# A change to a kernel

A Trainium2 kernel in Tile. Each change is traced through the code before it is run; then its result is given, and at the end why.

## The inputs

From the reference program:

~~~python
D_MODEL = 2048
BATCH = 1
SEQ = 256
DEPTH = 1
LRU_WIDTH = D_MODEL
LRU_HEADS = 16
LRU_HEAD_DIM = LRU_WIDTH // LRU_HEADS
CONV_W = 4
LRU_C = 8.0
HEAD_DIM = 128
N_Q_HEADS = 16
N_KV_HEADS = 4
GQA_GROUP = N_Q_HEADS // N_KV_HEADS
WINDOW = 128
ATTN_WIDTH = N_Q_HEADS * HEAD_DIM
KV_WIDTH = N_KV_HEADS * HEAD_DIM
N_BRANCHES = 2
C_IN = 2 * LRU_WIDTH + ATTN_WIDTH + 2 * KV_WIDTH + N_BRANCHES * D_MODEL
SPLITS = tuple(np.cumsum([LRU_WIDTH, LRU_WIDTH, ATTN_WIDTH, KV_WIDTH, KV_WIDTH]).tolist())
FFN_HIDDEN = int(math.ceil(8 * D_MODEL / 3 / 256) * 256)
N_MOD = 6
EPS = 1e-6
kernel_name = "hybrid_rglru_swa_sink_adaln_block"
_drawn_inputs = setup_inputs
def setup_inputs(seed: int = 0) -> dict:
    key = jax.random.key(seed)
    ks = jax.random.split(key, 24)
    f32 = jnp.float32
    def nrm(k, shape, scale):
        return jax.random.normal(k, shape, f32) * scale
    a0 = jax.random.uniform(ks[11], (DEPTH, LRU_WIDTH), f32, 0.9, 0.999)
    p0 = a0 ** (1.0 / LRU_C)
    lru_lambda = jnp.log(p0) - jnp.log1p(-p0)
    return {
        "x": nrm(ks[0], (BATCH, SEQ, D_MODEL), 1.0),
        "c": nrm(ks[1], (BATCH, D_MODEL), 1.0),
        "ada_w": nrm(ks[2], (DEPTH, D_MODEL, N_MOD * D_MODEL), D_MODEL ** -0.5),
        "ada_b": nrm(ks[3], (DEPTH, N_MOD * D_MODEL), 0.01),
        "norm1_g": 1.0 + nrm(ks[4], (DEPTH, D_MODEL), 0.02),
        "w_in": nrm(ks[5], (DEPTH, D_MODEL, C_IN), D_MODEL ** -0.5),
        "b_in": nrm(ks[6], (DEPTH, C_IN), 0.01),
        "conv_w": nrm(ks[7], (DEPTH, CONV_W, LRU_WIDTH), CONV_W ** -0.5),
        "conv_b": nrm(ks[8], (DEPTH, LRU_WIDTH), 0.01),
        "lru_wa": nrm(ks[9], (DEPTH, LRU_HEADS, LRU_HEAD_DIM, LRU_HEAD_DIM), LRU_HEAD_DIM ** -0.5),
        "lru_ba": nrm(ks[10], (DEPTH, LRU_WIDTH), 0.01),
        "lru_wx": nrm(ks[12], (DEPTH, LRU_HEADS, LRU_HEAD_DIM, LRU_HEAD_DIM), LRU_HEAD_DIM ** -0.5),
        "lru_bx": nrm(ks[13], (DEPTH, LRU_WIDTH), 0.01),
        "lru_lambda": lru_lambda,
        "sinks": nrm(ks[14], (DEPTH, N_Q_HEADS), 0.5),
        "w_lru_out": nrm(ks[15], (DEPTH, LRU_WIDTH, D_MODEL), LRU_WIDTH ** -0.5),
        "w_attn_out": nrm(ks[16], (DEPTH, ATTN_WIDTH, D_MODEL), ATTN_WIDTH ** -0.5),
        "w_o": nrm(ks[17], (DEPTH, D_MODEL, D_MODEL), D_MODEL ** -0.5),
        "norm2_g": 1.0 + nrm(ks[18], (DEPTH, D_MODEL), 0.02),
        "w_ffn_in": nrm(ks[19], (DEPTH, D_MODEL, 2 * FFN_HIDDEN), D_MODEL ** -0.5),
        "w_ffn_out": nrm(ks[20], (DEPTH, FFN_HIDDEN, D_MODEL), FFN_HIDDEN ** -0.5),
        "final_g": 1.0 + nrm(ks[21], (D_MODEL,), 0.02),
    }
def setup_inputs(seed=0):
    import zlib
    import numpy as np
    out = dict(_drawn_inputs(seed))
    spreads = {}
    factors = {'ada_b': 2.782,
     'norm1_g': 4.259,
     'b_in': 4.816,
     'conv_b': 5.821,
     'lru_ba': 40.35,
     'lru_bx': 27.97,
     'sinks': 7.97,
     'norm2_g': 4.583,
     'final_g': 7.701}
    for name, (base, spread) in spreads.items():
        noise = np.random.default_rng([zlib.crc32(name.encode()), seed]).standard_normal(out[name].shape)
        drawn = base * np.exp(spread * noise) if base else spread * noise
        out[name] = __import__('jax').numpy.asarray(drawn.astype(out[name].dtype))
    for name, factor in factors.items():
        out[name] = (out[name] * factor).astype(out[name].dtype)
    return out
~~~

## The kernel

This version passes the check below. Parts that the changes do not touch are left out, as marked.

~~~python
import math
from bisect import bisect_left
from contextlib import ExitStack
import concourse.bass as bass
import concourse.tile as tile
from concourse import mybir
from concourse.masks import make_identity
from concourse._compat import with_exitstack
F32 = mybir.dt.float32
F32R = mybir.dt.float32r
AF = mybir.ActivationFunctionType
ALU = mybir.AluOpType
AX = mybir.AxisListType
PSUM = bass.MemoryType.PSUM
P = 128
D = 2048
S = 256
NK = D // P
HID = 5632
NH = HID // P
EPS = 1e-6
NEG = -1.0e30
QK = 128 ** -0.5
CH = 1024
V_C, V_N1, V_N2 = 0, 16, 32
V_BIN = 48
V_CW = V_BIN + 88
V_CB = V_CW + 64
V_BA, V_BX, V_LAM = V_CB + 16, V_CB + 32, V_CB + 48
V_ADA = V_CB + 64
V_SINK = V_ADA + 96
NV = V_SINK + 16
SL_U, SL_LG, SL_Q, SL_K, SL_V, SL_GL, SL_GA = 0, 4, 8, 12, 13, 14, 18
ADA_T = (0, 1, 2, 3, 4, 5)
AHEAD, N_HI, N_LO, N_ADA, N_B4 = 6, 4, 3, 2, 25
N_H, N_C = 8, 2
N_K = 1
N_WARM = (6, 15, 5)
N_WARM_2 = (2, 5)
N_PIECES, N_F, K_FIRST = 3, 4, 2
H_0 = 2.0
H_US = 0.07
AHEAD_T = 2.5
SLACK = (2.5, 3.0, 4.0, 2.0, 1.5)
HOLD = 4
LATE = 1.0
LOW = 1.0
T_START = (31.0, 33.0)
N_MADE, N_HOLD = 5, 4
T_SUM = (27.0, 18.5)
FETCHES = ((-3, 0, "g2"), (-1, 0, 0), (1, 0, 1)), ((-11, 1, "g2"), (-9, 1, 0), (-7, 1, 1), (-3, 1, "fg"))
SEVEN = tuple(range(2, 36, 4))
SEVEN_1 = (4, 6, 10, 12)
SEVEN_O = (0, 2, 4, 6)
def _order(text):
    order = []
    for word in text.split():
        ks, kind = word[1:].split("."), word[0]
        order += [
            (int(k), n) for k in ks
            for n in {"7": ("u", "v"), "u": ("u",), "v": ("v",), "b": (0, 1), "l": (0,), "r": (1,)}[kind]
        ]
    return order
ORDER_O = _order("b0.8 72.4.6 b10.12.14"), _order("l8.10 70 l12 72.4 l14.6 r8.10.12.14.6")
SLAB_G = 4
ORDER_1 = _order("l0.2 r0.2 b6.8.10.12 74 b14"), _order("b0.2 74.6 b8 710.12 b14")
TURNS = "PP" + "uPvPP" + "uPvuPvP" * 4 + "P" + "PPPPPPPP", "PP" + "uPvPP" + "uPvuPvP" * 4 + "P"
EARLY = NH - 2 * N_HOLD
N_SPARE = 5
T_PE, T_DVE, T_ACT, T_DMA = 2.724 / 1024, 1.13 / 1024, 0.95 / 1024, 1.46 / 1024
@with_exitstack
def hybrid_layer(
    ctx: ExitStack, tc, vecs, x_t, x_r, ada_k, ada_t, w_in, bv_row, bm_row, lru_w, w_lru, w_att, w_o,
    w_f1, w_f2a, w_f2d, w_f2b, w_f2c, fg_row, out,
):
    nc = tc.nc
    ctx.enter_context(tc.manual_schedule())
    const = ctx.enter_context(tc.tile_pool(name="const", bufs=1))
    wp = ctx.enter_context(tc.tile_pool(name="wp", bufs=1))
    bp = ctx.enter_context(tc.tile_pool(name="bp", bufs=N_B4 + N_H + N_ADA + N_C))
    sp = ctx.enter_context(tc.tile_pool(name="sp", bufs=2))
    ps = ctx.enter_context(tc.tile_pool(name="ps", bufs=8, space=PSUM))
    dp = ctx.enter_context(tc.tile_pool(name="dp", bufs=1, space=bass.MemoryType.DRAM))
    used = {"b4": 0, "m": 0}
    room = {"b4": N_B4 - 1, "m": 4}
    def free(b4=0, m=0):
        used["b4"] -= b4
        used["m"] -= m
    def b4(name, dt=F32, shape=(4, S)):
        used["b4"] += 1
        return bp.tile([P, *shape], dt, tag="b4", name=name)
    def h_tiles(name):
        ts = [bp.tile([P, 2, 2, S], F32R, tag="b4", name=f"{name}{i}") for i in range(N_H)]
        return [[ts[kt // 2][:, kt % 2, i, :] for i in range(2)] for kt in range(NK)]
    def sum_bank(name):
        return ps.tile([P, 512], F32, tag="bank", name=name)
    def wtile(name):
        return ps.tile([P, 2, S], F32, tag="bank", name=name)
    def mtile(name):
        used["m"] += 1
        return sum_bank(name)
    def f32(ap):
        return ap.bitcast(F32)
    def rows(t):
        return slice(t * P, (t + 1) * P)
    def early_root():
        nc.scalar.activation(sp.tile([P, 1], F32, tag="st", name="early"), eps_t, AF.Sqrt)
    vec = const.tile([P, NV], F32, name="vec")
    nc.sync.dma_start(vec, vecs)
    def load_x(name):
        ts = []
        for q in range(4):
            t = b4(f"{name}{q}")
            nc.sync.dma_start(t, x_t[:, 4 * q:4 * q + 4, :])
            ts.append(t)
        return ts
# ... lines 117 to 120 left out
    ones = const.tile([P, P], F32, name="ones")
    nc.vector.memset(ones, 1.0)
    eps_t = const.tile([P, 1], F32, name="eps_t")
    nc.vector.memset(eps_t, EPS)
    ident = const.tile([P, P], F32, name="ident")
    make_identity(nc, ident)
    def keep_warm(n, of_w=False):
        warm = in_rows_of(wtile("warm")) if of_w else mtile("warm")
        for _ in range(n):
            nc.tensor.matmul(warm[:, 0:P], lhsT=ones, rhs=ones, start=True, stop=True)
        free(m=0 if of_w else 1)
    keep_warm(N_WARM[0])
    cact = const.tile([P, NK], F32, name="cact")
    nc.scalar.activation(cact, vec[:, V_C:V_C + NK], AF.Silu)
    early_root()
    crow = [bp.tile([P, CH], F32, tag="b4", name=f"crow{j}") for j in range(N_C)]
    def crow_of(i):
        return crow[i // 2][:, i % 2 * 512:(i % 2 + 1) * 512]
# ... lines 139 to 147 left out
    def squares(q):
        for h in ((slice(0, 4),) if q < 3 else (slice(0, 2), slice(2, 4))):
            nc.scalar.activation(sqx[q][:, h, :], xT[q][:, h, :], AF.Square)
        a = sqx[q]
        for n in (2, 1):
            nc.vector.tensor_tensor(a[:, 0:n, :], a[:, 0:n, :], a[:, n:2 * n, :], op=ALU.add)
        if q in (1, 2):
            nc.vector.tensor_tensor(a[:, 0, :], a[:, 0, :], sqx[q - 1][:, 0, :], op=ALU.add)
    def c_rows(a, b):
        for i in range(a, b):
            nc.vector.tensor_copy(crow_of(i), c_ps[i])
            free(m=1)
# ... lines 160 to 168 left out
    def sum_first(a, b):
        for k in range(a, b):
            nc.tensor.matmul(
                sc_ps, lhsT=cact[:, k:k + 1].broadcast_to([P, P]), rhs=first[k // 8][:, k % 8, :],
                start=k == 0, stop=k == NK - 1,
            )
    clock = {"pe": 0.0, "dve": 0.0, "act": 0.0, "dma": 0.0, "more": 0.0, "slack": SLACK[0]}
    def charge(dve=0.0, act=0.0):
        clock["dve"] = max(clock["dve"], clock["pe"]) + dve
        clock["act"] = max(clock["act"], clock["pe"]) + act
    def on_pe(t):
        clock["more"] += t
    def load_time(cols):
        clock["dma"] = max(clock["dma"], clock["pe"]) + cols * T_DMA
        return clock["dma"] + 2
    posts = []
    streams = []
    sides = []
    def run_posts():
        for g in list(posts):
            try:
                charge(*next(g))
            except StopIteration:
                posts.remove(g)
    class Side:
        def __init__(self, gen, most=1):
            self.gen, self.most = gen, most
            self.cost = next(gen)
        def fits(self):
            c = self.cost
            return all(n == 0 or used[k] + n <= room[k] for k, n in zip(("b4", "m"), c[2:4])) and (len(c) < 5 or c[4]())
        def advance(self, force=False):
            if self.cost is None or not (force or self.fits()):
                return False
            charge(*self.cost[:2])
            self.cost = next(self.gen, None)
            return True
        def finish_to(self, there):
            while not there():
                assert self.advance(True)
        def finish(self, meanwhile):
            while self.cost is not None:
                if not self.advance():
                    clock["pe"] += 1
                    meanwhile()
    def run_sides(end):
        for s in sides:
            for _ in range(s.most):
                if s.cost is None:
                    break
                if max(clock["dve"], clock["pe"]) + s.cost[0] > end + clock["slack"]:
                    if s.fits():
                        return
                    break
                if max(clock["act"], clock["pe"]) + s.cost[1] > end + clock["slack"] or not s.advance():
                    break
    class Item:
        def __init__(self, src, cols, mm, post=None, keep=False, weight=1, used=None, before=()):
            self.src, self.cols, self.mm, self.post, self.keep, self.weight = src, cols, mm, post, keep, weight
            self.used, self.before = slice(*(used or (0, cols))), list(before)
            self.sums = None
    items = []
    live = {}
    at = {"fill": 0, "add": 0, "load": 0, "made": 0, "hi": 0, "lo": 0}
    def do_sum(j):
        def do(i):
            if items[i].sums is not None:
                items[i].sums[j]()
                load_time(CH)
        return do
    def do_load(i):
        src, cols = items[i].src, items[i].cols
        if callable(src):
            live[i] = [None, None, None, 0.0]
            return
        raw = wp.tile([P, CH], F32, tag="raw", name=f"raw{i}", bufs=AHEAD - 1)
        cs = items[i].used
        nc.sync.dma_start(raw[:, cs], src)
        live[i] = [raw, None, None, load_time(cs.stop - cs.start)]
    def do_made(i):
        src = items[i].src
        if callable(src):
            clock["dve"] = max(clock["dve"], live[i - 1][3])
            live[i][0], t = src(i)
            charge(t, 0)
            live[i][3] = clock["dve"]
    def do_hi(i):
        cs, keep = items[i].used, items[i].keep
        if keep:
            hi = b4(f"hi{i}", F32R, (CH,))
        else:
            hi = wp.tile([P, CH], F32R, tag="hi", name=f"hi{i}", bufs=N_HI)
        nc.scalar.copy(hi[:, cs], live[i][0][:, cs])
        clock["act"] = max(clock["act"], live[i][3])
        charge(0, (cs.stop - cs.start) * T_ACT)
        live[i][1], live[i][3] = hi, clock["act"]
    def do_lo(i):
        cs, keep = items[i].used, items[i].keep
        if keep:
            lo = b4(f"lo{i}", F32R, (CH,))
        else:
            lo = wp.tile([P, CH], F32R, tag="lo", name=f"lo{i}", bufs=N_LO)
        raw, hi = live[i][0], live[i][1]
        nc.vector.tensor_tensor(lo[:, cs], raw[:, cs], f32(hi[:, cs]), op=ALU.subtract)
        clock["dve"] = max(clock["dve"], live[i][3])
        charge((cs.stop - cs.start) * T_DVE, 0)
        live[i][2], live[i][3] = lo, clock["dve"]
    made = []
    def upto(what, fn, n):
        while at[what] < min(n, len(items)):
            fn(at[what])
            at[what] += 1
    starts = []
    def within(i, t):
        while len(starts) < len(items):
            last = items[len(starts) - 1]
            starts.append(starts[-1] + last.cols * T_PE * last.weight if starts else 0.0)
        return bisect_left(starts, starts[i] + t)
    def step(i):
        it = items[i]
        if not items[min(i + N_LO, len(items)) - 1].keep:
            run_posts()
        upto("load", do_load, i + AHEAD)
        upto("made", do_made, i + N_MADE)
        upto("hi", do_hi, i + N_HI)
        upto("lo", do_lo, i + N_LO)
        while made:
            made.pop()()
        if items[min(i + N_LO, len(items)) - 1].keep:
            run_posts()
        upto("fill", do_sum(0), within(i, T_SUM[0]))
        upto("add", do_sum(1), within(i, T_SUM[1]))
        for stage in it.before:
            charge(*stage())
        for h in streams:
            h.fetch()
        _, hi, lo, t = live.pop(i)
# ... lines 306 to 309 left out
        clock["pe"], clock["more"] = end + clock["more"], 0.0
        if it.post is not None:
            posts.append(it.post())
    def in_rows_of(bank):
        return bank.rearrange("p j n -> p (j n)")
    def mm3s(jobs):
        for ps, (ah, al), (rh, _), start, _ in jobs:
            nc.tensor.matmul(ps, lhsT=ah, rhs=rh, start=start, stop=False, skip_group_check=True)
            nc.tensor.matmul(ps, lhsT=al, rhs=rh, start=False, stop=False, skip_group_check=True)
        for ps, (ah, _), (_, rl), _, stop in jobs:
            nc.tensor.matmul(ps, lhsT=ah, rhs=rl, start=False, stop=stop, skip_group_check=True)
    def add_slab(slab, name, act, k0, k1, post, before=None, late=0):
        banks = []
        def products(a, b):
            def go(hi, lo):
                if a == k0 + late and before is not None:
                    before()
                if a == k0:
                    banks.extend(wtile(f"{name}_{k0}_{i}") for i in range(2))
                jobs = []
                for t in range(2):
                    for kt in range(a, b):
                        acts = [x[:, rows(t)] for x in act(kt)]
                        w = [x[:, (kt - a) * 512:(kt - a + 1) * 512] for x in (hi, lo)]
                        jobs.append((in_rows_of(banks[t]), acts, w, kt == k0, kt == k1 - 1))
                if b < k1:
                    mm3s(jobs)
                    return
                for t in range(2):
                    mm3s(jobs[t * (b - a):(t + 1) * (b - a)])
            return go
        for a in range(k0, k1, 2):
            b = min(a + 2, k1)
            items.append(Item(
                slab[:, a * 512:b * 512], (b - a) * 512, products(a, b), (lambda: post(banks)) if b == k1 else None,
            ))
    SUMS = 4
    FIRST, SECOND = ("p", "00", "01"), (*"qru", "10")
    def seven(loads, block, by_k, act, bank, first_of, last_of, post=None):
        got, quad = {}, []
        where = {(k, n): (k, n * 512) if by_k else (n, k * 512) for k in range(2) for n in range(2)}
        def products(*jobs):
            def go(hi, lo):
                todo = []
                for a, c0, to in jobs:
                    w = [h[:, c0:c0 + 512] for h in (hi, lo)]
                    todo.append((bank(to), act(a), w, first_of(to), last_of(to)))
                mm3s(todo)
            return go
        def fill():
            x = got["x"] = bp.tile([P, CH], F32, tag="b4", name="wx")
            for j in range(2):
                nc.gpsimd.dma_start(x[:, j * 512:(j + 1) * 512], block(0, 1))
        def add():
            for j in range(2):
                nc.gpsimd.dma_start(got["x"][:, j * 512:(j + 1) * 512], block(j, j), accum_op=ALU.add)
        def first(i):
            return got["x"], 0
        def second(i):
            def raw(*kn):
                l, c0 = where[kn]
                return live[quad[l].at][0][:, c0:c0 + 512]
            y = bp.tile([P, CH], F32, tag="b4", name="wy")
            nc.vector.tensor_tensor(y[:, 0:512], got["x"][:, 0:512], raw(1, 1), op=ALU.add)
            r10 = raw(1, 0)
            made.append(lambda: nc.vector.tensor_tensor(y[:, 512:], y[:, 0:512], r10, op=ALU.add))
            return y, 1.2
# ... lines 377 to 388 left out
    def put(half):
        for it in half:
            it.at = len(items)
            items.append(it)
    def sums_of(to, a11, a12, a21, a22):
        s1, s2, s3, s4 = (to[:, i, :] for i in range(SUMS))
        nc.vector.tensor_tensor(s1, a21, a22, op=ALU.subtract)
        nc.vector.tensor_tensor(s3, a11, a21, op=ALU.subtract)
        nc.vector.tensor_tensor(s2, s1, a11, op=ALU.subtract)
        nc.vector.tensor_tensor(s4, a12, s2, op=ALU.add)
    def add_quads(name, slabs, order, parts, sums, folded, ends):
        banks, v, halves_of = {}, [], {}
        touched = [
# ... lines 402 to 404 left out
        def bank(to):
            if to not in banks:
                banks[to] = sum_bank(f"{name}{to}")
            return banks[to]
        def first_of(to):
            new = to not in begun
            begun.add(to)
            return new
        def is_last(i):
            return lambda to: not any(to in t for t in touched[i + 1:])
# ... lines 415 to 429 left out
        def act(k):
            def of_a(a):
                if a > 2:
                    return [sums(k)[:, h, a - 3, :] for h in range(2)]
                return [h[:, rows(a // 2)] for h in parts(k + (a > 0))]
            return of_a
# ... lines 436 to 469 left out
    modc = const.tile([P, 6, NK], F32, name="modc")
    class Halves:
        def __init__(self, srcs):
            self.srcs, self.got, self.n, self.own = srcs, [], 0, 0
            self.spare, self.limit, self.ahead = lambda: False, len(srcs), AHEAD_T
        def fetch(self):
            while self.n < min(len(self.srcs), self.limit) and clock["dma"] < clock["pe"] + self.ahead:
                if self.own < N_ADA:
                    t = bp.tile([P, CH], F32, tag="b4", name=f"aw{self.n}")
# ... lines 479 to 488 left out
        def here(self):
            return bool(self.got) and self.got[0][2] < clock["pe"] + LATE
        def take(self):
            t, kind, _ = self.got.pop(0)
            if kind == "own":
                self.own -= 1
            else:
                free(b4=1)
            return t
# ... lines 498 to 520 left out
    def hact(kt):
        while kt not in h_done:
            if not hmod.advance() and not ada.advance():
                clock["pe"] += 1
                halves.fetch()
        return h[kt]
    normed = set()
    h_done = set()
    def x_norm(kt, n):
        x = xT[kt // 4][:, kt % 4:kt % 4 + n, :]
        nc.vector.tensor_tensor(x, x, rx.unsqueeze(1).broadcast_to([P, n, S]), op=ALU.mult)
        normed.update(range(kt, kt + n))
    hx = {}
    def h_f32(kt):
        tj = hx[kt] = sp.tile([P, S], F32, tag="t2", name=f"hx{kt}")
        nc.scalar.activation(
            tj, xT[kt // 4][:, kt % 4, :], AF.Identity, bias=modc[:, 0, kt:kt + 1], scale=modc[:, 1, kt:kt + 1],
        )
    def h_low(kt):
        nc.vector.tensor_tensor(h[kt][1], hx[kt], f32(h[kt][0]), op=ALU.subtract)
        h_done.add(kt)
# ... lines 542 to 562 left out
        free(b4=4)
        make_mask()
    START = [s + g for g in range(4) for s in (SL_U, SL_LG)] + [SL_K, SL_V] + list(range(SL_Q, SL_Q + 4))
    ready = set()
    acc, ga = {}, {}
    def start_post(i, s, last):
        def post(banks):
            if i == 0:
                acc[s] = b4(f"acc{s}")
            a = acc[s].rearrange("p (t a) n -> p t (a n)", t=2)
            for t in range(2):
                if i > 0 or s == SL_V:
                    nc.vector.tensor_tensor(a[:, t, :], in_rows_of(banks[t]), a[:, t, :] if i else bvb[0], op=ALU.add)
                else:
                    nc.scalar.copy(a[:, t, :], in_rows_of(banks[t]))
            yield (1.4, 0) if i > 0 or s == SL_V else (0, 1.3)
            if i == 0 and s == SL_V:
                free(b4=1)
            if not last:
                return
            if s != SL_V:
                if s not in START[-4:]:
                    yield 0, 0
                for j in range(4):
                    for t in range(2):
                        nc.tensor.transpose(banks[j // 2][:, j % 2, rows(t)], a[:, t, j * P:(j + 1) * P], ident)
                on_pe(0.87)
                for j in range(4):
                    v = V_BIN + 4 * s + j
                    nc.scalar.activation(acc[s][:, j, :], banks[j // 2][:, j % 2, :], AF.Identity, bias=vec[:, v:v + 1])
                yield 0, 1.7
            ready.add(s)
        return post
    def piece_ready(i):
        def before():
            if i == N_PIECES - 1:
                sides[:0] = mix
                halves.spare = lambda: False
                clock["slack"] = SLACK[2]
        return before
    def slower():
        clock["slack"] = SLACK[4]
        return 0, 0
    def faster():
        clock["slack"] = SLACK[2]
        return 0, 0
    bvb = []
    def load_bias():
        bvb.append(b4("bvb", F32, (512,)))
        nc.sync.dma_start(bvb[0], bv_row.partition_broadcast(P))
    class First:
        def __init__(self, slabs):
            self.slabs, self.w, self.banks = slabs, {}, []
        def load(self, kt):
            for n, s in enumerate(self.slabs):
                if n % 2 == 0:
                    t = b4(f"wf{kt}{n}", F32, (2, 512))
                self.w[kt, n] = t[:, n % 2, :]
                nc.sync.dma_start(t[:, n % 2, :], w_in[s][:, kt * 512:(kt + 1) * 512])
        def products(self, kt, n):
# ... lines 623 to 632 left out
            if n % 2:
                free(b4=1)
        def post(self, n):
            for _ in start_post(0, self.slabs[n], False)(self.banks[n]):
                pass
            if n > 1:
                free(m=2)
# ... lines 640 to 654 left out
    for i in range(N_PIECES):
        for n in range(N_F if i == 0 else 0, len(START)):
            s, k0, k1 = START[n], ends[i][n], ends[i + 1][n]
            add_slab(
                w_in[s], f"wi{s}", hact, k0, k1, start_post(i, s, k0 < NK == k1),
                piece_ready(i) if s == START[0] else load_bias if (i, s) == (0, SL_K) else None,
            )
            if (i, n) == (N_PIECES - 1, len(START) - 4):
                items[-1].before.append(slower)
    items[-1].before.append(faster)
    gate_d = {m: dp.tile([NK, P], F32, name=f"gate_d{m}") for m in (2, 5)}
    def ada_to(*ms):
        while not {(m, kt) for m in ms for kt in range(NK)} <= cols_done:
            if not ada.advance():
                clock["pe"] += 1
                halves.fetch()
    def gate_rows(m):
        ada_to(m)
        ps = mtile(f"g{m}_ps")
        nc.tensor.transpose(ps[0:NK, 0:P], modc[:, m, :], ident)
        row = sp.tile([P, S], F32, tag="t2", name=f"g{m}_row")
        nc.scalar.copy(row[0:NK, 0:P], ps[0:NK, 0:P])
        free(m=1)
        nc.gpsimd.dma_start(gate_d[m], row[0:NK, 0:P])
    def gate_half(m, h):
        return gate_d[m][8 * h:8 * h + 8, :].rearrange("k p -> (k p)").partition_broadcast(P)
    nsp = const.tile([P, NK], F32, name="nsp")
    psp = const.tile([P, NK], F32, name="psp")
    def decay(_):
        lam = vec[:, V_LAM:V_LAM + NK]
        e_ = sp.tile([P, NK], F32, tag="sm", name="e_")
        z_ = sp.tile([P, NK], F32, tag="sm2", name="z_")
        w_ = sp.tile([P, NK], F32, tag="sm3", name="w_")
# ... lines 688 to 711 left out
    def lru(g):
# ... lines 713 to 717 left out
        def cw(k, j):
            c = V_CW + 16 * k + 4 * g + j
            return vec[:, c:c + 1]
# ... lines 721 to 734 left out
        waiting = []
        def sigmoids():
            for ps, dst, i, vb in waiting:
                for j in range(2):
                    h = 4 * g + 2 * i + j
                    nc.scalar.activation(dst[:, 2 * i + j, :], ps[:, j, :], AF.Sigmoid, bias=vec[:, vb + h:vb + h + 1])
            waiting.clear()
            free(m=2)
# ... lines 743 to 755 left out
        free(b4=1)
# ... lines 757 to 781 left out
        free(b4=5)
        yield 0, 0
        yield 0, 1
        yh, yl = b4(f"yh{g}", F32R), b4(f"yl{g}", F32R)
        nc.scalar.copy(yh, uc)
        yield 1.13, 0
        nc.vector.tensor_tensor(yl, uc, f32(yh), op=ALU.subtract)
        free(b4=1)
        y_hi[g], y_lo[g] = yh, yl
    masks = []
    def make_mask():
        mask = sp.tile([P, 256], F32, tag="rx", name="mask", bufs=1)
        masks.append(mask)
        nc.vector.memset(mask, 0.0)
        nc.gpsimd.affine_select(
            out=mask[:, 0:P], in_=mask[:, 0:P], compare_op=ALU.is_gt, fill=NEG, base=0,
            pattern=[[1, P]], channel_multiplier=-1,
        )
        nc.gpsimd.affine_select(
            out=mask[:, P:256], in_=mask[:, P:256], compare_op=ALU.is_ge, fill=NEG, base=0,
            pattern=[[-1, P]], channel_multiplier=1,
        )
    at_hi, at_lo = {}, {}
    def attention(g):
        yield 0, 0, 3, 0, lambda: len(y_hi) == 4
        qT, kT = acc[SL_Q + g], acc[SL_K]
        vt = acc[SL_V].rearrange("p (t a) n -> p t (a n)", t=2)
        oh, ol = b4(f"oh{g}", F32R), b4(f"ol{g}", F32R)
        sink = vec[:, V_SINK + 4 * g:V_SINK + 4 * g + 4]
        for blk in range(2):
# ... lines 812 to 835 left out
            mx = sp.tile([P, 4], F32, tag="mx", name=f"mx{g}{blk}")
            nm = sp.tile([P, 4], F32, tag="nm", name=f"nm{g}{blk}")
            den = sp.tile([P, 4], F32, tag="den", name=f"den{g}{blk}")
            es = sp.tile([P, 4], F32, tag="es", name=f"es{g}{blk}")
# ... lines 840 to 842 left out
            nc.vector.tensor_scalar(nm, mx, -1.0, None, op0=ALU.mult)
            nc.vector.tensor_tensor(es, sink, mx, op=ALU.subtract)
            yield 0, 2.0 + 0.5 * blk
            nc.scalar.activation(es, es, AF.Exp)
# ... lines 847 to 863 left out
            for kb in range(blk + 1):
                pT = sp.tile([P, 512], F32, tag="t2", name=f"pT{g}{blk}{kb}")
                nc.scalar.copy(pT, pts[kb])
                pTs.append(pT)
            free(m=blk + 1)
# ... lines 869 to 875 left out
            yield 0, 0.55
            nc.scalar.copy(oh[:, :, dst], pov)
            yield 0.6, 0
            nc.vector.tensor_tensor(ol[:, :, dst], pov, f32(oh[:, :, dst]), op=ALU.subtract)
            free(m=1)
        free(b4=2)
        at_hi[g], at_lo[g] = oh, ol
    def mixers(todo):
        for f, g in todo:
            yield from f(g)
    gl, m_hi, m_lo, m_sum = {}, {}, {}, {}
    bias = {}
    def load_gate_bias(s):
        def before():
            bias[s] = sp.tile([P, 512], F32, tag="bm", name=f"bm{s}", bufs=1)
            nc.sync.dma_start(bias[s], bm_row[(s - SL_GL) * 512:(s - SL_GL + 1) * 512].partition_broadcast(P))
        return before
    def gate_post(s, i, to):
        def post(banks):
            dst, b = b4(f"gate{s}", F32, (2, 512)), bias.pop(s)
            for t in range(2):
                nc.vector.tensor_tensor(dst[:, t, :], in_rows_of(banks[t]), b, op=ALU.add)
            yield 1.4, 0
            nc.scalar.activation(dst, dst, AF.Sigmoid)
            to[i] = dst
            yield 0, 1.1
        return post
    def gated(banks, g):
        for t in range(2):
            nc.vector.tensor_tensor(g[:, t, :], in_rows_of(banks[t]), g[:, t, :], op=ALU.mult)
    def lru_post(s):
        def post(banks):
            clock["slack"] = SLACK[1]
            if s == 3:
                free(b4=8)
                halves.spare = lambda: len(halves.got) - halves.own < N_SPARE and not h2 and (
                    len(at_lo) == 4 or used["b4"] + 4 <= room["b4"]
                )
            gated(banks, gl[s])
            yield 1.4, 0
        return post
    def turned(rows_, name):
        pts = [mtile(f"{name}{i}").rearrange("p (j n) -> p j n", n=S) for i in range(2)]
        for j in range(4):
            for t in range(2):
                nc.tensor.transpose(pts[j // 2][:, j % 2, rows(t)], rows_[:, t, j * P:(j + 1) * P], ident)
        on_pe(0.87)
        return pts
    def parts_of(pts, hi, lo):
        for i in range(2):
            nc.scalar.copy(hi[:, 2 * i:2 * i + 2, :], pts[i])
        yield 0, 1.2
        for i in range(2):
            nc.vector.tensor_tensor(lo[:, 2 * i:2 * i + 2, :], pts[i], f32(hi[:, 2 * i:2 * i + 2, :]), op=ALU.subtract)
        free(m=2)
        yield 1.4, 0
    def att_post(s):
        def post(banks):
            gated(banks, ga[s])
            yield 1.4, 0
            nc.vector.tensor_tensor(ga[s], ga[s], gl[s], op=ALU.add)
            yield 1.13, 0
            yield 0, 0
            pts = turned(ga[s], f"mt{s}")
            yield 0, 0
            mh, ml = b4(f"mh{s}", F32R), b4(f"ml{s}", F32R)
            for i in range(2):
                nc.scalar.copy(mh[:, 2 * i:2 * i + 2, :], pts[i])
            fs = {}
            for j in range(2):
                if 4 * s + 2 * j in SEVEN_O:
                    x = fs[j] = b4(f"ms{s}{j}", F32, (8, P))
                    nc.scalar.copy(x[:, 0:2, :], pts[j][:, :, 0:P])
                    nc.scalar.copy(x[:, 2, :], pts[j][:, 1, P:])
            yield 0, 1.2 + 0.7 * len(fs)
            for i in range(2):
                nc.vector.tensor_tensor(
                    ml[:, 2 * i:2 * i + 2, :], pts[i], f32(mh[:, 2 * i:2 * i + 2, :]), op=ALU.subtract
                )
            yield 1.4, 0
            for j, x in fs.items():
                sums_of(x[:, 3:7, :], x[:, 0, :], x[:, 1, :], pts[j][:, 0, P:], x[:, 2, :])
                yield 0.9, 0
            free(m=2)
            m_hi[s], m_lo[s] = mh, ml
            free(b4=2)
            for j, x in fs.items():
                m = m_sum[4 * s + 2 * j] = b4(f"mp{s}{j}", F32R, (2, SUMS, P))
                nc.scalar.copy(m[:, 0], x[:, 3:7, :])
                yield 0, 0.6
                nc.vector.tensor_tensor(m[:, 1], x[:, 3:7, :], f32(m[:, 0]), op=ALU.subtract)
                free(b4=1)
                yield 0.6, 0
        return post
    def force(g):
        return any([m.advance() for m in mix])
    def of(his, los, until=None):
        def act(kt):
            g = kt // 4
            while until is not None and g not in los:
                assert until(g), (used, [x.cost for x in mix])
            while until is None and g not in los:
                run_posts()
            return his[kt // 4][:, kt % 4, :], los[kt // 4][:, kt % 4, :]
        return act
    for i in range(4):
        add_slab(w_in[SL_GL + i], f"wgl{i}", hact, 0, NK, gate_post(SL_GL + i, i, gl), load_gate_bias(SL_GL + i), 4)
    yact = of(y_hi, y_lo, lambda g: force(g))
    aact = of(at_hi, at_lo, lambda g: force(g))
    for s in range(4):
        add_slab(w_lru[s], f"wl{s}", yact, 0, NK, lru_post(s))
    for i in range(4):
        add_slab(w_in[SL_GA + i], f"wga{i}", hact, 0, NK, gate_post(SL_GA + i, i, ga), load_gate_bias(SL_GA + i), 4)
    g1 = []
    def first_gate():
        gate_rows(2)
        for h in range(2):
            g1.append(b4(f"g1{h}", F32, (CH,)))
            nc.gpsimd.dma_start(g1[h], gate_half(2, h))
    for s in range(4):
        add_slab(w_att[s], f"wa{s}", aact, 0, NK, att_post(s), first_gate if s == 3 else None)
    x1d = dp.tile([S, D], F32, name="x1d")
    xr, x1T, pts = [], {}, {}
    ss2 = const.tile([P, 2, 4], F32, name="ss2")
    def load_rows(s):
        def before():
            xr.append(b4(f"xr{s}", F32, (2, 512)))
            nc.sync.dma_start(xr[s], x_r[:, s * 512:(s + 1) * 512].rearrange("(t p) n -> p t n", p=P))
            if s == 3:
                ada_to(3, 4)
            return 0, 0
        return before
    def keep_rows(s):
        nc.sync.dma_start(x1d[:, s * 512:(s + 1) * 512].rearrange("(t p) n -> p t n", p=P), xr[s])
    def g1_of(s):
        return g1[s // 2][:, s % 2 * 512:(s % 2 + 1) * 512]
    def o_post(s):
        def post(banks, v):
            if s == 3:
                second_norm([banks["01"], banks["11"]])
                return
            clock["slack"] = SLACK[3]
            if s == 2:
                early_root()
            y = b4(f"yo{s}", F32, (2, 512))
            own = [banks[f"{t}{s % 2}"] for t in range(2)]
            if s == 2:
                for t in range(2):
                    nc.vector.tensor_tensor(v[0][:, t, :], own[t], v[0][:, t, :], op=ALU.add)
                yield 1.2, 0
                nc.vector.tensor_tensor(y, v[0], over_rows(s), op=ALU.mult)
                yield 1.13, 0
                free(b4=1)
            else:
                for t in range(2):
                    nc.vector.tensor_tensor(y[:, t, :], own[t], g1_of(s), op=ALU.mult)
                yield 1.2, 0
                yield 0, 0
            nc.vector.tensor_tensor(xr[s], xr[s], y, op=ALU.add)
            yield 1.13, 0
            if s < 2:
                yield 0, 0
                yield 0, 0
            for t in range(2):
                nc.scalar.activation(y[:, t, :], xr[s][:, t, :], AF.Square, accum_out=ss2[:, t, s:s + 1])
            assert s == 2 or f"fold{s}" in ready
            keep_rows(s)
            free(b4=1)
            yield 0, 1.6
        return post
    def over_rows(s):
        return g1_of(s).unsqueeze(1).broadcast_to([P, 2, 512])
    def folded(*slabs):
        def fold(v):
            for s in slabs:
                x = v[s % 2]
                nc.vector.tensor_tensor(x, x, over_rows(s), op=ALU.mult)
                yield 1.13, 0
                nc.vector.tensor_tensor(xr[s], xr[s], x, op=ALU.add)
                ready.add(f"fold{s}")
                free(b4=1)
                yield 1.13, 0
        return fold
    mact = of(m_hi, m_lo)
    def msum(k):
        while k not in m_sum:
            run_posts()
        return m_sum[k]
    for i, fold in enumerate((folded(0, 1), folded(3))):
        start = len(items)
        last = [[k for k, n in ORDER_O[i] if n == j][-1] for j in range(2)]
        add_quads(
            f"wo{i}", [w_o[2 * i], w_o[2 * i + 1]], ORDER_O[i], mact, msum, fold,
            {(last[j], j): o_post(2 * i + j) for j in range(2)},
        )
        for j in range(2):
            items[start + 2 + j].before.append(load_rows(2 * i + j))
    def hold_sides():
        clock["slack"] = -1e9
        return 0, 0
    items[-HOLD].before.append(hold_sides)
    def turn(p, of_w=False):
        pt = wtile(f"pt{p}") if of_w else mtile(f"pt{p}").rearrange("p (j n) -> p j n", n=S)
        for j in range(2):
            for t in range(2):
                c = (2 * p + j) % 4 * P
                nc.tensor.transpose(pt[:, j, rows(t)], xr[p // 2][:, t, c:c + P], ident)
        pts[p] = (pt, 0 if of_w else 1)
    def turned_copy(p, eng):
        pt, m = pts.pop(p)
        x1T[p] = b4(f"x1T{p}", F32, (2, S))
        eng(x1T[p], pt)
        free(m=m)
    h2, h_sum = {}, {}
    def second_norm(banks):
# ... lines 1091 to 1096 left out
        for t in range(2):
# ... lines 1098 to 1100 left out
            if t == 0:
                turned_copy(0, nc.scalar.copy)
        keep_rows(3)
        turn(4, True)
        sr = sp.tile([P, 2], F32, tag="rc", name="sr")
# ... lines 1106 to 1111 left out
        r2, diag = b4("r2")[:, 0, :], y[:, 0, 0:S]
        nc.vector.tensor_scalar(diag[:, rows(0)], ident, sr[:, 0:1], None, op0=ALU.mult)
        nc.scalar.activation(diag[:, rows(1)], ident, AF.Copy, scale=sr[:, 1:2])
        r2_ps = wtile("r2_ps")[:, 0, :]
        keep_warm(N_WARM_2[0], True)
        nc.tensor.matmul(r2_ps, lhsT=ones, rhs=diag, start=True, stop=True)
        keep_warm(N_WARM_2[1], True)
        def scaled(p, r):
            if p in pts:
                (pt, m), x1T[p] = pts.pop(p), b4(f"x1T{p}", F32, (2, S))
            else:
                pt, m = x1T[p], 0
            for j in range(2):
                nc.vector.scalar_tensor_tensor(
                    x1T[p][:, j, :], pt[:, j, :], modc[:, 4, 2 * p + j:2 * p + j + 1], r, op0=ALU.mult, op1=ALU.mult
                )
            free(m=m)
        def high(p):
            for j in range(2):
                kt = 2 * p + j
                nc.scalar.activation(hh[kt][0], x1T[p][:, j, :], AF.Identity, bias=modc[:, 3, kt:kt + 1])
        def low(p):
            for j in range(2):
                kt = 2 * p + j
                nc.vector.scalar_tensor_tensor(
                    hh[kt][1], x1T[p][:, j, :], modc[:, 3, kt:kt + 1], f32(hh[kt][0]),
                    op0=ALU.add, op1=ALU.subtract,
                )
        lows = set()
        def rest():
            turn(7)
            for p in range(NK // 2):
                if p + 2 < NK // 2:
                    low(p + 2)
                    lows.add(p + 2)
                if p + 3 < NK // 2:
                    scaled(p + 3, r2)
                    high(p + 3)
                yield 1.33, 1.4
        def token_sums():
            for k in SEVEN_1:
                while k // 2 not in lows:
                    yield 0, 0
                x = x1T[k // 2]
# ... lines 1156 to 1158 left out
                hs = sp.tile([P, 512], F32, tag="t2", name=f"hs{k}").rearrange("p (i n) -> p i n", n=P)
                sums_of(hs, x[:, 0, rows(0)], x[:, 1, rows(0)], x[:, 0, rows(1)], x[:, 1, rows(1)])
                h_sum[k] = b4(f"hs{k}", F32R, (2, SUMS, P))
                nc.scalar.copy(h_sum[k][:, 0], hs)
                yield 1.0, 0.6
                nc.vector.tensor_tensor(h_sum[k][:, 1], hs, f32(h_sum[k][:, 0]), op=ALU.subtract)
                yield 0.6, 0
        scaled(0, r2_ps)
        high(0)
        nc.scalar.copy(r2, r2_ps)
        low(0)
        scaled(1, r2)
# ... lines 1171 to 1175 left out
        charge(3.5, 1.6)
        posts.extend((rest(), token_sums()))
    f_hi, f_lo, f_sum = {}, {}, {}
    def h2act(kt):
        return h2["parts"][kt]
    def f_parts(s, pts):
# ... lines 1182 to 1188 left out
        if plain_:
            fc = b4(f"fc{s}", F32R, (2, 2, S))
            nc.scalar.copy(fc[:, 0], pts[plain_[0]])
        for j in seven_:
            fs = f_sum[4 * s + 2 * j] = b4(f"fs{s}{j}", F32, (8, P))
            nc.scalar.copy(fs[:, 0:2, :], pts[j][:, :, 0:P])
            nc.scalar.copy(fs[:, 2, :], pts[j][:, 1, P:])
        yield 0, 1.3
        if plain_:
            nc.vector.tensor_tensor(fc[:, 1], pts[plain_[0]], f32(fc[:, 0]), op=ALU.subtract)
            f_hi[s], f_lo[s] = fc[:, 0], fc[:, 1]
        for j in seven_:
            fs = f_sum[4 * s + 2 * j]
            sums_of(fs[:, 3:7, :], fs[:, 0, :], fs[:, 1, :], pts[j][:, 0, P:], fs[:, 2, :])
        free(m=2)
        yield 1.5, 0
    def add_pair(s):
        order = ORDER_1[min(s, 1)]
        def gated_rows(banks, v):
# ... lines 1208 to 1220 left out
            yield from f_parts(s, pts)
        start = len(items)
        add_quads(f"f{s}", [w_f1[s], w_f1[11 + s]], order, h2act, lambda k: h_sum[k], None, {(14, 1): gated_rows})
        if s == SLAB_G:
            items[start + 2].before.append(all_modulations)
    def all_modulations():
        gate_rows(5)
        return 0, 0
    for s in range(11):
# ... lines 1230 to 1232 left out
    def last_first():
        fin["ss"] = const.tile([P, 2, 5], F32, name="ss3")
    def x2_of(t, a, b):
        return fin["x2", t, a // CH][:, a % CH:(b - 1) % CH + 1]
    def g2_of(a, b):
        return fin["g2", a // CH][:, a % CH:(b - 1) % CH + 1]
    def fg_of(a, b):
        return fin["fg", a // CH][:, a % CH:(b - 1) % CH + 1]
    def bank(t, n):
        if (t, n) not in fin:
            fin[t, n] = sum_bank(f"pf{t}{n}")
        return fin[t, n]
    def fetch(h, *what):
        def stage():
            cs = slice(h * CH, (h + 1) * CH)
            for t in what:
                if t == "fg":
                    x = fin["fg", h] = bp.tile([P, CH], F32, tag="b4", name=f"fg{h}")
                    nc.sync.dma_start(x, fg_row[cs].partition_broadcast(P))
                elif t == "g2":
                    x = fin["g2", h] = bp.tile([P, CH], F32, tag="b4", name=f"g2{h}")
                    nc.sync.dma_start(x, gate_half(5, h))
                else:
                    x = fin["x2", t, h] = bp.tile([P, CH], F32, tag="b4", name=f"x2{t}{h}")
                    nc.sync.dma_start(x, x1d[rows(t), cs])
            return 0, 0
        return stage
    def out_products(jobs, t2=(0, 1), hold=None, after=None):
        def go(hi, lo):
            if hold is not None:
# ... lines 1263 to 1265 left out
            mm3s([
                (
                    bank(t, n), [x[:, rows(t)] for x in fact(kt)], [w[:, c0:c0 + 512] for w in (hi, lo)],
                    kt == 0, kt == (EARLY - 2 if (t, n) == (1, 3) else NH) - 1,
                )
# ... lines 1271 to 1277 left out
        def parts_high():
            hi = parts[0] = b4(f"ah{n}_{k}", F32R, (8, P))
            nc.scalar.copy(hi[:, 0:7, :], f_sum[k][:, 0:7, :])
            return 0, 0.9
        def parts_low():
            lo = parts[1] = b4(f"al{n}_{k}", F32R, (8, P))
            nc.vector.tensor_tensor(lo[:, 0:7, :], f_sum[k][:, 0:7, :], f32(parts[0][:, 0:7, :]), op=ALU.subtract)
            return 1.0, 0
        def own(to):
            if to not in "pqru":
                return bank(int(to[0]), n + int(to[1]))
            if k == SEVEN[0]:
                fin[to] = sum_bank(f"p{to}{n}")
            return fin[to]
# ... lines 1292 to 1299 left out
    def combined(n):
# ... lines 1301 to 1303 left out
        def add(t, j, x):
            y = sp.tile([P, 512], F32, tag="t2", name=f"yv{n}{t}{j}")
            x2 = x2_of(t, (n + j) * 512, (n + j + 1) * 512)
            nc.vector.tensor_tensor(y, x, g2_of((n + j) * 512, (n + j + 1) * 512), op=ALU.mult)
            nc.vector.tensor_tensor(x2, y, x2, op=ALU.add)
# ... lines 1309 to 1321 left out
        free(b4=2)
# ... lines 1323 to 1325 left out
    def add_block(t, ps, c0, cols, dst=None):
        x2 = x2_of(t, c0, c0 + cols)
        y = sp.tile([P, 512], F32, tag="t2", name=f"y{t}_{c0}")[:, :cols]
        nc.vector.tensor_tensor(y, ps, g2_of(c0, c0 + cols), op=ALU.mult)
        dst = x2 if dst is None else dst
        nc.vector.tensor_tensor(dst, y, x2, op=ALU.add)
        return y, dst
    def residual(t, n):
        y, x2 = add_block(t, fin[t, n], n * 512, 512)
        yield
        nc.scalar.activation(y, x2, AF.Square, accum_out=fin["ss"][:, t, n:n + 1])
    def blocks(n0, n1):
        def post():
            last = None
            for n in range(n0, n1):
                for t in range(2):
                    g = residual(t, n)
                    next(g)
                    if last is not None:
                        next(last, None)
                    last = g
                    yield 1.2, 0.7
            next(last, None)
            for t in range(2):
                for _ in range((18, 6)[t] * (n1 - n0 - 1)):
                    yield 0, 0
                x2 = x2_of(t, n0 * 512, n1 * 512)
                nc.vector.tensor_tensor(x2, x2, fg_of(n0 * 512, n1 * 512), op=ALU.mult)
                yield 0.6 * (n1 - n0), 0.7 * (1 - t)
# ... lines 1355 to 1378 left out
    held = []
    def root(t, ss, bias):
        r = sp.tile([P, 1], F32, tag="r3", name=f"r3{t}")
        nc.scalar.activation(r, ss, AF.Sqrt, bias=bias, scale=1.0 / D)
        return r
    def finish_first():
        for _ in residual(0, 3):
            pass
        st = sp.tile([P, 1], F32, tag="st", name="st30")
# ... lines 1388 to 1396 left out
    def early_rows():
        add_block(1, fin[1, 3], 3 * 512, 512)
        early_root()
        yield 1.2, 0
    def last_rows():
        for i in range(2):
            ps = fin["late", i] = wtile(f"late{i}")[:, 0, :]
            for n, (hi, lo, (kt, _, c0)) in enumerate(held):
                mm3s([(
                    ps, [a[:, rows(1)] for a in fact(kt)], [w[:, c0 + i * 256:c0 + (i + 1) * 256] for w in (hi, lo)],
                    n == 0, n == len(held) - 1,
                )])
    def finish_last():
# ... lines 1410 to 1416 left out
        pre = sp.tile([P, 1], F32, tag="st", name="st31")
# ... lines 1418 to 1448 left out
    def fetch_to(n):
        halves.spare, halves.limit, halves.ahead = lambda: halves.n < n, n, 1e9
        halves.fetch()
# ... lines 1452 to 1463 left out
    rc = sp.tile([P, 2], F32, tag="rc", name="rc")
    nc.scalar.activation(rc, ssc[:, 0:2], AF.Sqrt, bias=eps_t, scale=1.0 / D)
    free(m=1)
    sum_first(NK // 2, NK)
    def until(cols):
        while not cols <= cols_done:
            ada.advance(True)
# ... lines 1471 to 1479 left out
    rx = sp.tile([P, S], F32, tag="rx", name="rx", bufs=1)
# ... lines 1481 to 1491 left out
    hx[0] = sp.tile([P, S], F32, tag="t2", name="hx0")
    nc.vector.tensor_scalar(hx[0], x0, modc[:, 0, 0:1], None, op0=ALU.add)
    normed.update((0, 1))
    free(b4=6, m=1)
# ... lines 1496 to 1536 left out
    def slabs(w):
        n = w.shape[1] // 512
        return w.reshape(NK, P, n, 512).transpose(2, 1, 0, 3).reshape(n, P, NK * 512)
    def pairs(w):
        return w.reshape(-1, 2, P, 512).transpose(0, 2, 1, 3).reshape(-1, P, CH)
# ... lines 1542 to 1564 left out
def kernel(**inputs):
# ... lines 1566 to 1569 left out
    for name, a in _layout(inputs).items():
        arrays[f"in_{name}_dram"] = a
        args.append(
            nc.dram_tensor(f"in_{name}_dram", a.shape, mybir.dt.from_np(a.dtype), kind="ExternalInput").ap()
        )
    args.append(nc.dram_tensor("out_dram", (S, D), F32, kind="ExternalOutput").ap())
# ... lines 1576 to 1580 left out
~~~

## The check

Each version is built for the chip and then run in the instruction-level simulator with its race detector on. The run must end, and the outputs must be finite and agree with the reference within bounds. A version can fail by a data race, a semaphore race, a deadlock, NaN or inf, wrong values, a read of memory that it has not written, or a refusal by the build. The simulator fills memory that was never written with NaN and refuses most reads of bytes that still belong to an earlier tile. Tile gives a tile its slot at its first write; tiles of one tag take their slots in the order in which the code first writes them, while other ready work may be reordered; a deadlock over slots is found when the kernel is built.

## Change 1, to the kernel above

~~~diff
--- before.py
+++ after.py
@@ -51,7 +51,8 @@
 FETCHES = ((-3, 0, "g2"), (-1, 0, 0), (1, 0, 1)), ((-11, 1, "g2"), (-9, 1, 0), (-7, 1, 1), (-3, 1, "fg"))
 SEVEN = tuple(range(2, 36, 4))
 SEVEN_1 = (4, 6, 10, 12)
-SEVEN_O = (0, 2, 4, 6)
+SEVEN_O = (8, 10, 12)
+SEVEN_A = (2, 6, 10)
 def _order(text):
     order = []
     for word in text.split():
@@ -61,7 +62,8 @@
             for n in {"7": ("u", "v"), "u": ("u",), "v": ("v",), "b": (0, 1), "l": (0,), "r": (1,)}[kind]
         ]
     return order
-ORDER_O = _order("b0.8 72.4.6 b10.12.14"), _order("l8.10 70 l12 72.4 l14.6 r8.10.12.14.6")
+ORDER_A = _order("b0.4 72 l8 76 l12 710 r8 l14 r12.14"), _order("b0.4.8 u2 l12 v2 76.10 r12 l14 r14")
+ORDER_O = _order("b0.2.4.6 78.10.12 b14"), _order("l0.2 78 l4 710.12 l14.6 r0.2.4.14.6")
 SLAB_G = 4
 ORDER_1 = _order("l0.2 r0.2 b6.8.10.12 74 b14"), _order("b0.2 74.6 b8 710.12 b14")
 TURNS = "PP" + "uPvPP" + "uPvuPvP" * 4 + "P" + "PPPPPPPP", "PP" + "uPvPP" + "uPvuPvP" * 4 + "P"
@@ -930,9 +932,13 @@
         free(m=2)
         yield 1.4, 0
     def att_post(s):
-        def post(banks):
-            gated(banks, ga[s])
-            yield 1.4, 0
+        def post(banks, v):
+            x = v[s % 2]
+            for t in range(2):
+                nc.vector.tensor_tensor(x[:, t, :], banks[f"{t}{s % 2}"], x[:, t, :], op=ALU.add)
+            nc.vector.tensor_tensor(ga[s], x, ga[s], op=ALU.mult)
+            free(b4=1)
+            yield 2.4, 0
             nc.vector.tensor_tensor(ga[s], ga[s], gl[s], op=ALU.add)
             yield 1.13, 0
             yield 0, 0
@@ -958,7 +964,7 @@
                 yield 0.9, 0
             free(m=2)
             m_hi[s], m_lo[s] = mh, ml
-            free(b4=2)
+            free(b4=2 + (len(SEVEN_A) if s == 3 else 0))
             for j, x in fs.items():
                 m = m_sum[4 * s + 2 * j] = b4(f"mp{s}{j}", F32R, (2, SUMS, P))
                 nc.scalar.copy(m[:, 0], x[:, 3:7, :])
@@ -992,8 +998,40 @@
         for h in range(2):
             g1.append(b4(f"g1{h}", F32, (CH,)))
             nc.gpsimd.dma_start(g1[h], gate_half(2, h))
-    for s in range(4):
-        add_slab(w_att[s], f"wa{s}", aact, 0, NK, att_post(s), first_gate if s == 3 else None)
+        return 0, 0
+    at_sum = {}
+    def att_sums():
+        for k in SEVEN_A:
+            g, j = k // 4, k % 4
+            while g not in at_lo:
+                yield 0, 0
+            a = sp.tile([P, 512], F32, tag="t2", name=f"aa{k}").rearrange("p (i n) -> p i n", n=S)
+            hs = sp.tile([P, 512], F32, tag="t2", name=f"as{k}").rearrange("p (i n) -> p i n", n=P)
+            nc.vector.tensor_tensor(a, f32(at_hi[g][:, j:j + 2, :]), f32(at_lo[g][:, j:j + 2, :]), op=ALU.add)
+            yield 0.6, 0
+            sums_of(hs, a[:, 0, rows(0)], a[:, 1, rows(0)], a[:, 0, rows(1)], a[:, 1, rows(1)])
+            yield 1.0, 0
+            m = b4(f"ap{k}", F32R, (2, SUMS, P))
+            nc.scalar.copy(m[:, 0], hs)
+            yield 0, 0.6
+            nc.vector.tensor_tensor(m[:, 1], hs, f32(m[:, 0]), op=ALU.subtract)
+            at_sum[k] = m
+            yield 0.6, 0
+    def asum(k):
+        while k not in at_sum:
+            run_posts()
+        return at_sum[k]
+    def begin_sums():
+        posts.append(att_sums())
+        return 0, 0
+    items[-3].before.append(begin_sums)
+    for i in range(2):
+        start = len(items)
+        add_quads(
+            f"wa{i}", [w_att[2 * i], w_att[2 * i + 1]], ORDER_A[i], aact, asum, None,
+            {(14, j): att_post(2 * i + j) for j in range(2)},
+        )
+    items[start + 12].before.append(first_gate)
     x1d = dp.tile([S, D], F32, name="x1d")
     xr, x1T, pts = [], {}, {}
     ss2 = const.tile([P, 2, 4], F32, name="ss2")
~~~

### Trace

1. The hunks, in order.
 - Constants: `SEVEN_O` becomes (8, 10, 12), `SEVEN_A` = (2, 6, 10) is new, `ORDER_A` is new and `ORDER_O` changes.
 - `att_post` takes `(banks, v)`, adds a bank to `x = v[s % 2]`, multiplies into `ga[s]` and frees one b4. At s == 3 it frees three more.
 - `first_gate` now returns (0, 0).
 - `att_sums` writes two "t2" tiles and one b4 tile per k; `asum` waits for them; `begin_sums` hangs on `items[-3]`.
 - The four `add_slab(w_att...)` calls become two `add_quads`, and `first_gate` moves to `items[start + 12].before`.

2. Do the new orders cover every k once? `ORDER_A[0]` expands to (0,0),(0,1),(4,0),(4,1),(2,u),(2,v),(8,0),(6,u),(6,v),(12,0),(10,u),(10,v),(8,1),(14,0),(12,1),(14,1). Plain pairs 0, 4, 8, 12, 14 occur on both sides, and sevens 2, 6, 10 have both halves. `ORDER_A[1]` holds the same set, with (12,0) between (2,u) and (2,v). `ORDER_O` has plain 0, 2, 4, 6, 14 and sevens 8, 10, 12. Coverage is complete, and the post at (14, j) follows the last product on side j in each wa order.

3. Are the new operands in `att_post` legal? `banks[f"{t}{s % 2}"]` is the [P, 512] float32 tile of `sum_bank`, and `x[:, t, :]` has 512 columns. It is the form `o_post` uses for s == 2. Each VectorE add takes one tensor input from PSUM, which meets the Trainium skill's PSUM limit of one such input. `gl[s]` and `ga[s]` are (2, 512), so the product matches. Legal.

4. Are the sums made before use? `asum(2)` is reached after the plain products of k = 0 and 4. Those call `aact`, whose `until(g)` forces the mixers until `at_lo[0]` and `at_lo[1]` exist. For k = 10, (8,0) precedes and forces g = 2. `run_posts` then drives `att_sums` forward, and `at_sum[k] = m` follows both writes of `m`. The Python loop ends and no unwritten tile is read. `f32(at_hi...)` is an SBUF bitcast with matching (2, 256) shapes.

5. Does splitting u2 and v2 lose a raw tile that `second` reads through `live[quad[l].at]`? The passing `TURNS` contains "uPv", but numbers are better. If a seven is four items, one item between the halves puts the first item at most four before y. `upto("made", do_made, i + N_MADE)` with 5 makes y at step iy-4, ahead of `live.pop(i)` in that step. The raw tile is live. The raw ring has five slots, and the window holds fewer than five later raw loads because x and y use none. Closed; the item layout inside `seven` is left out.

6. How do the two "t2" tiles of `att_sums` behave beside the other users of the two-slot tag? `a` is written, then `yield 0.6, 0`, and only then `sums_of` writes `hs`. If attention for blk = 1 runs in that gap, `pT` for kb = 0 takes the second slot, and `pT` for kb = 1 wants the slot of `a` or that of `pT` for kb = 0. The slot of `a` is released by `sums_of`, whose first instruction writes `hs`, which comes later in the tag order. A cycle is possible if the matmul that reads `pT` for kb = 0 cannot run first. Whether attention still runs after `items[-3]` depends on simulated clocks and lines left out. This is possible, not certain.

7. PSUM banks in one quad. The tag "bank" has `bufs=8`, which is every bank there is. A quad names 00, 01, 10, 11, and `FIRST, SECOND = ("p", "00", "01"), (*"qru", "10")` adds p, q, r, u. That makes eight distinct tiles, opened at first touch by `bank(to)`. In both wa orders the plain items open 00, 01, 10, 11; a u half opens p; a v half opens q, r, u.

8. Do the turned banks fit? `att_post(1)` takes two mtiles early in wa1. With four plain banks and p, that is seven; q, r and u follow only after (12,0). The mtiles' readers are ACT and VectorE copies that need no later product of that quad, so waiting for them can end. The same holds for s = 3 in wo0.

9. Where does `first_gate` fall now? Counting items in wa1, with two items per half: b0.4.8 are 0 to 5, u2 is 6 and 7, l12 is 8, v2 is 9 and 10, 76 is 11 to 14, 710 is 15 to 18, then r12, l14, r14 at 19 to 21. Item 12 is inside the second seven. With one item per half, item 12 would be (10,v), again before the sevens end.

10. What is open there? After v2 all eight banks hold partial sums. p receives products until (10,u); q, r and u until (10,v); 00 and 10 until (14,0); 01 and 11 until (14,1). The stage runs `gate_rows(2)`, whose `ps = mtile(...)` is a ninth tile of the tag, first written by `nc.tensor.transpose(ps[0:NK, 0:P], ...)`. `mtile` only counts `used["m"]` and does not look at the quad's banks.

11. Can that transpose get a slot? The oldest bank is released only after its evacuation, which needs products written after the transpose on the same TensorE stream. `ctx.enter_context(tc.manual_schedule())` makes TensorE issue its instructions in the order written, so the later products cannot pass it. The transpose waits for the slot, and the slot waits for products behind the transpose. In the old code `first_gate` ran in an `add_slab` with two banks open, and `all_modulations` sits at `start + 2`, before p, q, r, u are opened. The cycle follows if `add_quads`, partly left out, keeps p to u in place across its sevens, as the accumulating scheme and the single `v` pair indicate.

12. Tile space in "b4": `at_sum` adds three and v two, while fewer `m_sum` tiles are live early. The total cannot be formed exactly, since wx, wy and halves follow clocks in hidden lines.

13. Weighing: values and operand shapes trace clean. The moved `gate_rows` asks for a ninth PSUM bank while eight are open, on every schedule; the "t2" interleaving is a weaker route to the same kind of failure. The forecast is a deadlock over slots found at the build.

Verdict before the run: it deadlocks (chance of passing: 24 in 100).

### Result

The version deadlocked.

~~~text
DeadlockException: Deadlock detected!
Tile g2_ps_6349 (needed by I-6350, InstMatmult from kernel.py::676) is waiting for a slot of tag 'bank' of pool 'ps' (bufs=8); all of that tag's slots are held by wa100_6106, wa101_6139, wa110_6107, wa111_6140, wa1p_6271, wa1q_6326, wa1r_6309, wa1u_6310.
Tile lo251_6363 (needed by I-6364, InstTensorTensor from kernel.py::274) is waiting for a slot of tag 'lo' of pool 'wp' (bufs=3); all of that tag's slots are held by lo248_6323, lo249_6337, lo250_6347.
Tile raw258_6407 (needed by I-6408, InstDMACopy from kernel.py::248) is waiting for a slot of tag 'raw' of pool 'wp' (bufs=5); all of that tag's slots are held by raw251_6317, raw252_6333, raw255_6371, raw256_6386, raw257_6398.
If the tiles on a line above must be live at the same time, raise bufs= for their tag or give some of them another tag.
  line 1614, in kernel: with tile.TileContext(nc) as tc:
~~~

## Trying a fix

Steps 9 to 11 of the trace found this fault. The message's g2_ps_6349 is `gate_rows(2)`'s transpose hung on `items[start + 12]`; its eight holders are wa1's 00, 01, 10, 11, p, q, r and u, which fill `bufs=8`. The lo251 and raw258 waits are followers.

~~~diff
--- before.py
+++ after.py
@@ -1032,5 +1032,5 @@
             {(14, j): att_post(2 * i + j) for j in range(2)},
         )
-    items[start + 12].before.append(first_gate)
+    items[start + 5].before.append(first_gate)
     x1d = dp.tile([S, D], F32, name="x1d")
     xr, x1T, pts = [], {}, {}
~~~

Before item 5 of wa1 only 00, 01, 10 and 11 are open; p likely opens at item 6. By then `run_posts` has issued the reads of the banks and turned tiles of `att_post(0)` and `att_post(1)`, so `g2_ps` waits for no later product. The two `g1` tiles hold b4 slots seven items longer, before wa1's `v` pair is likely made. That space, an unfinished `ada_to(2)` and a hidden fault in wo0 or beyond are the remaining risks. Chance of passing: 73 in 100.

The patched version passed the check.

The patch cures the fault. The passing run confirms that a slot for `g2_ps` comes free at item 5; it does not show separately that p opens at item 6 or when wa1's `v` is made, which the forecast only called likely from left-out lines. The patched version was not run on a chip. Every product change stays; given up are seven items of b4 space for the `g1` pair. No other printed stage needed mending for this check.

## Why change 1 failed

The rule is the bank count, `bufs=8` in the code, together with the order on TensorE, which `tc.manual_schedule()` keeps as written. A stage inside a quad may take a tile of the tag only while some bank is free or can be released without a product issued after that stage.

What protected these lines before was the place of the call. `first_gate` was the `before` of an `add_slab`, which runs it ahead of `banks.extend`, so the slab's own two banks were not yet open. The same holds for `all_modulations` at `start + 2`, where a quad has only its plain banks open.

On a chip. The build stops while the instructions are being ordered, so no program exists and nothing reaches a chip.

The trace in hindsight. The forecast of a deadlock was right. Steps 9 to 11 decided it.

Step 11 is false in one detail: "`first_gate` ran in an `add_slab` with two banks open". In `add_slab`, `before()` comes ahead of `banks.extend`, so that slab had opened none; only banks of earlier slabs and tiles of `mtile` from posts or sides could still be held.

Steps 9 and 11 rested partly on left-out lines of `seven` and `add_quads`. The message fits the count of two items per half: `lo248` to `lo250` agree with `start` = 236, and `raw253` and `raw254` are absent from the raw list, as the two made items of the seven at k = 10 would be.

The "t2" code of step 6 stands unchanged in the patched version, so that cycle did not occur in this build. Step 12's b4 doubt did not stop it either, although the `g1` tiles are now taken earlier.

To carry over. When a stage that takes a PSUM tile moves into a longer accumulation group, count the banks open at its new position, and, if they fill the tag, check whether any can be released without a product that is issued after it on TensorE.
